# A change to a kernel

A Trainium2 kernel in Tile. Each change is traced through the code before it is run; then its result is given, and at the end why.

## The inputs

From the reference program:

~~~python
D_MODEL = 1024
BATCH = 1
SEQ = 1024
DEPTH = 2
N_A_LAYERS = DEPTH // 2
N_B_LAYERS = DEPTH - N_A_LAYERS
SSM_WIDTH = D_MODEL
GROUP = 16
N_GROUPS = SSM_WIDTH // GROUP
STATE = 64
DT_MIN = 1e-3
DT_MAX = 1e-1
N_HEADS = 16
HEAD_DIM = D_MODEL // N_HEADS
ATTN_WIDTH = N_HEADS * HEAD_DIM
Q_BLOCK = 128
EPS = 1e-6
kernel_name = "yoco_s5_fox_adaln_hybrid"
_drawn_inputs = setup_inputs
def setup_inputs(seed: int = 0) -> dict:
    key = jax.random.key(seed)
    ks = iter(jax.random.split(key, 40))
    f32 = jnp.float32
    def nrm(shape, scale):
        return scale * jax.random.normal(next(ks), shape, f32)
    D, E, G, P, NA, NB = D_MODEL, SSM_WIDTH, N_GROUPS, STATE, N_A_LAYERS, N_B_LAYERS
    AW, H = ATTN_WIDTH, N_HEADS
    inp = {}
    inp['x'] = nrm((BATCH, SEQ, D), 1.0)
    inp['c'] = nrm((BATCH, D), 1.0)
    inp['a_norm_g'] = 1.0 + nrm((NA, D), 0.02)
    inp['a_mod_w'] = nrm((NA, D, 3 * D), 0.5 * D ** -0.5)
    inp['a_mod_b'] = nrm((NA, 3 * D), 0.02)
    inp['a_w_in'] = nrm((NA, D, 2 * E), D ** -0.5)
    inp['a_log_dt'] = jax.random.uniform(next(ks), (NA, G), f32, math.log(DT_MIN), math.log(DT_MAX))
    inp['a_A_re'] = -0.5 + nrm((NA, G, P), 0.01)
    inp['a_A_im'] = math.pi * jnp.broadcast_to(jnp.arange(P, dtype=f32), (NA, G, P)) + nrm((NA, G, P), 0.01)
    inp['a_B_re'] = nrm((NA, G, P, GROUP), (2 * GROUP) ** -0.5)
    inp['a_B_im'] = nrm((NA, G, P, GROUP), (2 * GROUP) ** -0.5)
    inp['a_C_re'] = nrm((NA, G, GROUP, P), 0.5)
    inp['a_C_im'] = nrm((NA, G, GROUP, P), 0.5)
    inp['a_D'] = nrm((NA, E), 1.0)
    inp['a_w_glu'] = nrm((NA, E, E), E ** -0.5)
    inp['a_b_glu'] = nrm((NA, E), 0.02)
    inp['a_w_out'] = nrm((NA, E, D), E ** -0.5)
    inp['kv_norm_g'] = 1.0 + nrm((D,), 0.02)
    inp['kv_mod_w'] = nrm((D, 2 * D), 0.5 * D ** -0.5)
    inp['kv_mod_b'] = nrm((2 * D,), 0.02)
    inp['kv_w'] = nrm((D, 2 * AW + H), D ** -0.5)
    inp['kv_f_bias'] = jax.random.uniform(next(ks), (H,), f32, 1.0, 4.0)
    inp['k_norm_g'] = 1.0 + nrm((HEAD_DIM,), 0.02)
    inp['b_norm_g'] = 1.0 + nrm((NB, D), 0.02)
    inp['b_mod_w'] = nrm((NB, D, 3 * D), 0.5 * D ** -0.5)
    inp['b_mod_b'] = nrm((NB, 3 * D), 0.02)
    inp['b_w_in'] = nrm((NB, D, 2 * AW), D ** -0.5)
    inp['q_norm_g'] = 1.0 + nrm((NB, HEAD_DIM), 0.02)
    inp['b_w_out'] = nrm((NB, AW, D), AW ** -0.5)
    return inp
def setup_inputs(seed=0):
    import zlib
    import numpy as np
    out = dict(_drawn_inputs(seed))
    spreads = {}
    factors = {'a_norm_g': 8.0,
     'a_mod_b': 7.971,
     'a_A_re': 8.0,
     'a_b_glu': 8.0,
     'kv_norm_g': 8.0,
     'kv_mod_b': 8.0,
     'k_norm_g': 8.0,
     'b_norm_g': 8.0,
     'b_mod_b': 7.332,
     'q_norm_g': 8.0}
    for name, (base, spread) in spreads.items():
        noise = np.random.default_rng([zlib.crc32(name.encode()), seed]).standard_normal(out[name].shape)
        drawn = base * np.exp(spread * noise) if base else spread * noise
        out[name] = jnp.asarray(drawn.astype(out[name].dtype))
    for name, factor in factors.items():
        out[name] = (out[name] * factor).astype(out[name].dtype)
    return out
~~~

## The kernel

This version passes the check below. Parts that the changes do not touch are left out, as marked.

~~~python
import itertools
import math
from contextlib import ExitStack
import numpy as np
import concourse.bass as bass
import concourse.tile as tile
from concourse import mybir
from concourse.bass_utils import run_bass_kernel_spmd
from concourse.masks import make_identity
F32 = mybir.dt.float32
F32R = mybir.dt.float32r
BF16 = mybir.dt.bfloat16
AF = mybir.ActivationFunctionType
ALU = mybir.AluOpType
PSUM = bass.MemoryType.PSUM
DRAM = bass.MemoryType.DRAM
P = 128
D = 1024
KT = D // P
L = 1024
NG = 64
GC = 16
NS = 64
TC = 8
NCH = L // TC
NH = 16
HD = 64
HL = L // 2
# ... lines 29 to 32 left out
U_FIRST = 4
# ... lines 34 to 40 left out
def trunk(tc, a, out):
    nc = tc.nc
    V, S, G, T, Q = nc.vector, nc.scalar, nc.gpsimd, nc.tensor, nc.sync
    top = ExitStack()
    with top:
# ... lines 46 to 48 left out
        dram = top.enter_context(tc.tile_pool(name="dram", bufs=1, space=DRAM))
        pj = top.enter_context(tc.tile_pool(name="pj", bufs=2, space=PSUM))
        modx = ExitStack()
        modp = modx.enter_context(tc.tile_pool(name="modp", bufs=2, side="right"))
        def ctile(shape, nm, dt=F32):
            return cst.tile(shape, dt, name=nm, tag=nm)
        ident = ctile([P, P], "ident")
# ... lines 56 to 64 left out
        Q.dma_start(out=c_b, in_=a["c"].broadcast_to([P, D]))
        Q.dma_start(out=vecs, in_=a["vecs"])
        vec, at0 = {}, 0
        for nm, w in (("a_g", 8), ("kv_g", 8), ("b_g", 8), ("b_glu", 8), ("kg", 1), ("qg", 1), ("modb", 64)):
# ... lines 69 to 71 left out
        def weight_strip(src, shape, l_eng=None, pool=None):
            raw = (pool or wpool).tile(shape, F32, name="w_raw", tag="w_raw", bufs=2 if pool else 1)
            Q.dma_start(out=raw, in_=src)
            hi = wpool.tile(shape, F32R, name="w_hi", tag="w_hi")
            lo = wpool.tile(shape, F32R, name="w_lo", tag="w_lo")
            split(raw, hi, lo, None, l_eng)
            return hi, lo
# ... lines 79 to 85 left out
        def split(x, hi, lo, h_eng=None, l_eng=None):
            copy_on(h_eng or S, hi, x)
            (l_eng or V).tensor_tensor(out=lo, in0=x, in1=hi.bitcast(F32), op=ALU.subtract)
        def act_tiles(more=0):
            return [[[apool.tile([P, HL + more * i], F32R, name=f"a{p}{k}_{i}", tag=f"a{p}{k}_{i}") for i in range(2)]
                     for k in range(KT)] for p in "HL"]
        def project_part(ps, w, act, half, ks, k0=0, k1=KT - 1):
# ... lines 93 to 100 left out
            ps = [pj.tile([P, HL], F32, name=f"pj_{nm}{i}", tag="pj") for i in range(2)]
# ... lines 102 to 124 left out
        def neg2_rsqrt(v, r, ps, o):
# ... lines 126 to 129 left out
            V.tensor_tensor(out=v, in0=v, in1=r, op=ALU.mult)
            V.scalar_tensor_tensor(out=o, in0=v, scalar=-3.0, in1=r, op0=ALU.add, op1=ALU.mult)
        def modulated(x, k, i, s, sh, act, pool=None, l_eng=None):
            sl = slice(HL * i, HL * i + HL)
            h = pool.tile([P, HL], F32, name="hmod", tag="hmod", bufs=2) if pool else x[k][:, sl]
            S.activation(act[0][k][i], x[k][:, sl], AF.Identity, scale=s[:, k:k + 1], bias=sh[:, k:k + 1])
            V.tensor_scalar(out=h, in0=x[k][:, sl], scalar1=s[:, k:k + 1], scalar2=sh[:, k:k + 1], op0=ALU.mult, op1=ALU.add)
            (l_eng or V).tensor_tensor(out=act[1][k][i], in0=h, in1=act[0][k][i].bitcast(F32), op=ALU.subtract)
        z_d = dram.tile([D, 2, HL], F32, name="z_d", tag="z_d")
        u_d = dram.tile([D, TC, NCH], F32, name="u_d", tag="u_d")
        y_d = dram.tile([KT, P, 8 * NCH], F32, name="y_d", tag="y_d")
        def y_rows(e):
            return y_d[e].rearrange("(i c) (g k) -> (c g) i k", c=GC, k=NCH)
        l0 = ExitStack()
        with l0:
            s5 = l0.enter_context(tc.tile_pool(name="s5", bufs=1, reuse_waits="tile"))
            x0x = ExitStack()
            xp = x0x.enter_context(tc.tile_pool(name="xp", bufs=1, reuse_waits="tile"))
            pj0 = x0x.enter_context(tc.tile_pool(name="pj0", bufs=1, space=PSUM, reuse_waits="tile"))
            tmp = x0x.enter_context(tc.tile_pool(name="s5tmp", bufs=1, reuse_waits="tile"))
            are = tmp.tile([P, NG], F32, name="are")
            aim = tmp.tile([P, NG], F32, name="aim")
            ldt = tmp.tile([NG, 1], F32, name="ldt")
            S.dma_start(out=ldt, in_=a["log_dt"])
            for hh in range(2):
# ... lines 155 to 165 stand in the diff
            sg_pm = halves("sg_pm", 1.0, -1.0)
            sg_mp = halves("sg_mp", -1.0, 1.0)
            tpi = halves("tpi", 2 * PI_LO, -2 * PI_LO)
            hpi = halves("hpi", math.pi / 2, math.pi / 2)
            e32 = float(np.float32(math.e))
            ecorr = (math.e - e32) / e32
            ebase = tmp.tile([P, NG], F32, name="ebase")
            G.memset(ebase, e32)
            def exp_exact(o, y, t, base):
                G.tensor_tensor(out=o, in0=base, in1=y, op=ALU.pow)
                V.tensor_scalar(out=t, in0=y, scalar1=ecorr, scalar2=1.0, op0=ALU.mult, op1=ALU.add)
                mul(o, o, t)
            dt1 = tmp.tile([NG, 1], F32, name="dt1")
            dt1t = tmp.tile([NG, 1], F32, name="dt1t")
            exp_exact(dt1, ldt, dt1t, ebase[0:NG, 0:1])
            ddt = tmp.tile([NG, NG], F32, name="ddt")
            V.tensor_scalar(out=ddt, in0=ident[0:NG, 0:NG], scalar1=dt1, scalar2=None, op0=ALU.mult)
            onest = tmp.tile([NG, P], F32, name="onest")
            G.memset(onest, 1.0)
            dps = pj0.tile([P, NG], F32, name="dps", tag="dps")
            T.matmul(dps[:, 0:NG], onest, ddt, start=True, stop=True)
            dt = tmp.tile([P, NG], F32, name="dt")
            V.tensor_copy(out=dt, in_=dps[:, 0:NG])
            t0 = tmp.tile([P, NG], F32, name="t0")
            mag = tmp.tile([P, NG], F32, name="mag")
            adt = tmp.tile([P, NG], F32, name="adt")
            adt1 = tmp.tile([P, NG], F32, name="adt1")
            mul(adt, are, dt)
            exp_exact(mag, adt, adt1, ebase)
            q2 = q2x = modp.tile([P, L], F32, name="q2x", tag="q2x", bufs=1)
            biz = ctile([P, KT], "biz")
            act = act_tiles(2)
            w01 = [None] * 2
            s_a, sc1, ga = (ctile([P, 8], nm) for nm in ("s_a", "sc1", "ga"))
            V.tensor_scalar(out=sc1, in0=vec["modb"][:, 8:16], scalar1=1.0, scalar2=None, op0=ALU.add)
            V.tensor_scalar(out=ga, in0=vec["a_g"], scalar1=-0.5, scalar2=None, op0=ALU.mult)
            u01 = [[pj0.tile([P, HL], F32, name=f"u{e}_{c}", tag=f"u{e}_{c}") for c in range(2)] for e in range(2)]
            def mod_tile(n):
                mw = xp.tile([P, D], F32, name="mwx", tag="xw", bufs=7)
                d = Q.dma_start(out=mw, in_=a["modw"][n])
                gemv(mw, n)
                return d
            CH = ((0, 0, 512), (1, 0, 256), (1, 256, 514))
            TOK = (0, 512, 768)
            def in_part(ps, w, c, ks):
# ... lines 211 to 218 stand in the diff
            mps = [pj.tile([P, HL], F32, name=f"msx{i}", tag="pj") for i in range(2)]
            for k in range(KT):
                mod_tile(8 + k)
                xt = xp.tile([P, L], F32, name="xt", tag="xw", bufs=7)
                Q.dma_start(out=xt, in_=a["xT"][:, k, :])
                if k < 2:
                    w01[k] = weight_strip(a["a_w_in"][k], [P, KT, P])
                V.scalar_tensor_tensor(out=s_a[:, k:k + 1], in0=mod[:, 8 + k:9 + k], scalar=sc1[:, k:k + 1], in1=ga[:, k:k + 1],
                                       op0=ALU.add, op1=ALU.mult)
                for i in range(2):
                    hi, xs = act[0][k][i][:, 0:HL], xt[:, HL * i:HL * i + HL]
                    S.activation(hi, xs, AF.Copy, scale=s_a[:, k:k + 1])
                    V.scalar_tensor_tensor(out=act[1][k][i][:, 0:HL], in0=xs, scalar=s_a[:, k:k + 1], in1=hi.bitcast(F32),
                                           op0=ALU.mult, op1=ALU.subtract)
                sq = xp.tile([P, L], F32, name="sqx", tag="sqx", bufs=2)
                sq_end = S.activation(sq, xt, AF.Square).ins
                for i in range(2):
                    T.matmul(mps[i], onesm, sq[:, HL * i:HL * i + HL], start=(k == 0), stop=(k == KT - 1))
            for k in range(KT):
                for e in range(2):
                    for c in range(2):
                        in_part(u01[e][c], w01[e], c, (k,))
            raw2 = wpool.tile([P, KT, P], F32, name="w_raw", tag="w_raw", bufs=1)
            Q.dma_start(out=raw2, in_=a["a_w_in"][2])
            w2 = [xp.tile([P, KT, P], F32R, name=f"w2{i}", tag=f"w2{i}") for i in range(2)]
            split(raw2, *w2)
            for k in range(KT):
                last_mod = mod_tile(k)
                hi, b = act[0][k][1][:, HL:], vec["modb"][:, k:k + 1]
                m = mod[:, k:k + 1].broadcast_to([P, 2])
                S.activation(hi, m, AF.Identity, bias=b)
                last_lo = V.scalar_tensor_tensor(out=act[1][k][1][:, HL:], in0=m, scalar=b, in1=hi.bitcast(F32),
                                                 op0=ALU.add, op1=ALU.subtract).ins
            with tc.issue_after(sq_end):
                S.preload_act_table_set("natural_log_exp_and_others")
            vx = xp.tile([P, L], F32, name="vx")
# ... lines 255 to 310 stand in the diff
            mul(th[:, 0], aim, dt)
            for i in range(1, 8):
                S.activation(th[:, i], th[:, 0], AF.Copy, scale=float(4 << i))
            ta, tb = (tmp.tile([P, 8, NG], F32, name=f"ang{i}") for i in range(2))
            V.tensor_scalar(out=ta, in0=th, scalar1=1.0 / (2 * math.pi), scalar2=MAGIC, op0=ALU.mult, op1=ALU.add)
            V.tensor_scalar(out=ta, in0=ta, scalar1=MAGIC, scalar2=None, op0=ALU.subtract)
            c1 = 6.28125
            c2 = float(np.float32(np.round((2 * math.pi - c1) * 2 ** 22) / 2 ** 22))
            c3 = 2 * math.pi - c1 - c2
            for cc in (c1, c2, c3):
                V.scalar_tensor_tensor(out=th, in0=ta, scalar=-cc, in1=th, op0=ALU.mult, op1=ALU.add)
            V.tensor_scalar(out=th[:, 0], in0=th[:, 0], scalar1=PI_LO, scalar2=-PI_LO, op0=ALU.min, op1=ALU.max)
            V.scalar_tensor_tensor(out=tb[:, 0], in0=th[:, 0], scalar=-1.0, in1=th[:, 0], op0=ALU.mult, op1=ALU.max)
            sn, cs = ta[:, 0], tb[:, 0]
            S.activation(sn, th[:, 0], AF.Sin)
            S.activation(cs, tb[:, 0], AF.Sin, scale=-1.0, bias=hpi)
            turn = ta
            S.activation(turn[:, 1:], th[:, 1:], AF.Copy, scale=1.0 / (2 * math.pi))
            turn = [turn[:, i + 1].unsqueeze(2) for i in range(7)]
            ylo = s5.tile([P, NG, 16], F32, name="ylo", tag="ylo")
            xhi = s5.tile([P, NG, 8], F32, name="xhi", tag="xhi")
            S.activation(ylo[:, :, 0:1], turn[0], AF.Copy, scale=-1.0)
            G.memset(ylo[:, :, 1:2], 0.0)
            G.memset(xhi[:, :, 0:1], 0.0)
            S.activation(xhi[:, :, 1:2], turn[4], AF.Copy)
            for t, m, i in ((ylo, 2, 1), (ylo, 4, 2), (ylo, 8, 3), (xhi, 2, 5), (xhi, 4, 6)):
                tt(t[:, :, m:2 * m], t[:, :, 0:m], turn[i].broadcast_to([P, NG, m]), ALU.add)
# ... lines 338 to 347 stand in the diff
                tt(orr, u, w, ALU.subtract, eng)
                mul(u, xr, yi, eng)
                mul(w, xi, yr, eng)
                tt(oi, u, w, ALU.add, eng)
            pu = tmp.tile([P, NG, 8], F32, name="pu")
            pw = tmp.tile([P, NG, 8], F32, name="pw")
            minb = [s5.tile([P, 8, 8, GC], F32, name="minb0")]
# ... lines 355 to 369 stand in the diff
            mul(dec, dec, dec)
            den = tmp.tile([P, NG], F32, name="den")
            cr = tmp.tile([P, NG], F32, name="cr")
            ci = tmp.tile([P, NG], F32, name="ci")
            nr = tmp.tile([P, NG], F32, name="nr")
            mul(den, are, are)
# ... lines 376 to 391 stand in the diff
            with tc.issue_after(last_mod.ins):
# ... lines 393 to 529 stand in the diff
                return t.rearrange("p (j k) -> p j k", j=TC)
            def kj(t):
                return t.rearrange("p (k j) -> p j k", j=TC)
            def split_part(y, k, i):
                S.activation(jk(act[0][k][i]), part(y, i), AF.Copy)
                V.tensor_tensor(out=jk(act[1][k][i]), in0=part(y, i), in1=jk(act[0][k][i].bitcast(F32)), op=ALU.subtract)
# ... lines 536 to 542 stand in the diff
            for i in range(2):
                for k in range(KT - 1):
                    split_part(yls[k], k, i)
            for i in range(2):
                split_part(yls[KT - 1], KT - 1, i)
            wg = [weight_strip(a["a_w_glu"][e], [P, KT, P], V) for e in range(2)]
            psg = project_late(wg[0], act, "g0_")
        x1_d = dram.tile([D, L], F32, name="x1_d", tag="x1_d")
        mwp = modx.enter_context(tc.tile_pool(name="mwp", bufs=2, side="right", reuse_waits="tile"))
        lx = ExitStack()
        xnp = lx.enter_context(tc.tile_pool(name="xnp", bufs=1, side="right", reuse_waits="tile"))
        x1 = [xnp.tile([P, L], F32, name=f"x1_{k}", tag=f"x1_{k}") for k in range(KT)]
        l0b = ExitStack()
        wvx = ExitStack()
        with l0b:
            ypx = ExitStack()
            yp = ypx.enter_context(tc.tile_pool(name="yp", bufs=1, reuse_waits="tile"))
            wk = l0b.enter_context(tc.tile_pool(name="wk", bufs=2, side="right", reuse_waits="tile"))
            yd = {}
            q2p = yp.tile([P, 2, TC, 64], F32, name="q2p")
            S.activation(q2p, q2x.rearrange("p (h k j) -> p h j k", h=2, j=TC), AF.Copy)
            yt = [yp.tile([P, TC, NCH], F32, name=f"yt{k}", tag=f"yt{k}") for k in range(KT)]
            for e, i in [(e, i) for e in range(KT - 2) for i in range(2)] + [(e, i) for i in range(2) for e in (KT - 2, KT - 1)]:
                if i == 0 and e >= 2:
                    wg.append(weight_strip(a["a_w_glu"][e], [P, KT, P], V, wk))
# ... lines 568 to 590 left out
            wv = wvx.enter_context(tc.tile_pool(name="wv", bufs=2, reuse_waits="tile"))
            psa = top.enter_context(tc.tile_pool(name="psa", bufs=3, space=PSUM, side="right", reuse_waits="tile"))
            psb = top.enter_context(tc.tile_pool(name="psb", bufs=3, space=PSUM, side="right", reuse_waits="tile"))
# ... lines 594 to 621 left out
                    mps = pj.tile([P, HL], F32, name=f"ms1_{i}", tag="pj")
# ... lines 623 to 632 left out
        with l1a:
            hp = l1a.enter_context(tc.tile_pool(name="hp", bufs=2, reuse_waits="tile"))
# ... lines 635 to 657 left out
            def token_tile(w, t, nv=256):
                wh, wl = w
                ps = psa.tile([P, 512], F32, name="tkps", tag="psa")
                i, c0 = t // 4, P * (t % 4)
                n = 0
                for k in range(KT):
                    hh, ll = act[0][k][i][:, c0:c0 + P], act[1][k][i][:, c0:c0 + P]
# ... lines 665 to 704 left out
            def forget_gates():
                last = 0.0
                for i in range(2):
# ... lines 708 to 717 left out
                    V.tensor_tensor_scan(out=ft, data0=one_t[0:NH].broadcast_to([NH, HL]), data1=fa,
                                         initial=last, op0=ALU.mult, op1=ALU.add)
# ... lines 720 to 723 left out
            for j, job in enumerate(("v0", "v2", "k0", "k2", "q0", "q2")):
                kind, n0 = job[0], int(job[1])
                if job == "q0":
# ... lines 727 to 737 left out
                    at0 = top.enter_context(tc.tile_pool(name="at0", bufs=2, side="right", reuse_waits="tile"))
# ... lines 739 to 759 left out
        op = top.enter_context(tc.tile_pool(name="op", bufs=1, reuse_waits="tile"))
        o_t += [op.tile([P, L], F32, name=f"o_t{e}", tag=f"o_t{e}") for e in range(2, KT)]
        at_ = top.enter_context(tc.tile_pool(name="at", bufs=2, reuse_waits="tile"))
        msk = at0.tile([P, P], BF16, name="msk", tag="msk", bufs=1)
        G.memset(msk, 0.0)
        G.affine_select(out=msk, in_=msk, compare_op=ALU.is_ge, fill=BIG, base=0, pattern=[[-1, P]], channel_multiplier=1)
        idb = at0.tile([P, P], BF16, name="idb", tag="idb", bufs=1)
        V.tensor_copy(out=idb, in_=ident)
# ... lines 768 to 785 left out
                    ps = pj.tile([P, HL], F32, name=f"zb{p}_{i}", tag="pj")
# ... lines 787 to 821 left out
        def values(n, hd, c, prs):
# ... lines 823 to 828 left out
            for b0 in range(0, nb, 4):
# ... lines 830 to 844 left out
                for b in range(b0, b1):
                    T.matmul(ov, vhl[:, b, :], pth[:, b - b0, :], start=(b == 0), stop=False)
                    end = T.matmul(ov, vhl[:, b, :], ptl[:, b - b0, :], start=False, stop=(b == nb - 1)).ins
# ... lines 848 to 865 left out
        wf, parked, act2, done = {}, {}, [], set((k, 0) for k in range(KT - 2))
# ... lines 867 to 938 left out
        ps = f_tile(0, 1)
# ... lines 940 to 943 left out
        for e in range(2, KT):
            for i in range(int(e < F_ROWS), 2):
                final(project(wf_(e), act2, i, f"f{e}_{i}"), e, i)
def pack(inp):
    f = {k: np.asarray(v) for k, v in inp.items()}
    def strips(w, n=P):
        m = w.shape[1]
        return w.reshape(KT, P, m // n, n).transpose(2, 1, 0, 3)
    def cols(v):
        return v.reshape(-1, P).T
    perm = np.arange(D).reshape(KT, 8, GC).transpose(0, 2, 1).reshape(-1)
    f["a_w_in"] = np.concatenate([f["a_w_in"][:, :, 0:D], f["a_w_in"][:, :, D:][:, :, perm]], 2)
    f["a_w_glu"] = f["a_w_glu"][:, perm][:, :, perm]
    f["a_b_glu"] = f["a_b_glu"][:, perm]
    f["a_w_out"] = f["a_w_out"][:, perm]
    modw = np.concatenate([f["a_mod_w"][0].T, f["kv_mod_w"].T, f["b_mod_w"][0].T], 0)
    modb = np.concatenate([f["a_mod_b"][0], f["kv_mod_b"], f["b_mod_b"][0]])
    d = dict(
        xT=f["x"][0].T.reshape(KT, P, L).transpose(1, 0, 2),
        c=f["c"].reshape(1, D),
        modw=modw.reshape(64, P, D),
        vecs=np.concatenate([cols(f["a_norm_g"][0]), cols(f["kv_norm_g"]), cols(f["b_norm_g"][0]), cols(f["a_b_glu"][0]),
                             np.concatenate([f["k_norm_g"]] * 2).reshape(P, 1),
                             np.concatenate([f["q_norm_g"][0]] * 2).reshape(P, 1), cols(modb)], 1),
        f_bias=f["kv_f_bias"].reshape(NH, 1),
# ... lines 969 to 975 stand in the diff
        kv_wf=strips(f["kv_w"][:, 2 * D:], NH)[0],
        b_wz=strips(f["b_w_in"][0][:, D:]), b_w_out=strips(f["b_w_out"][0]),
    )
    return {k: np.ascontiguousarray(v) for k, v in d.items()}
def kernel(**inputs):
    import concourse.bacc as bacc
    arrays = pack(inputs)
    nc = bacc.Bacc("TRN2", target_bir_lowering=False, num_devices=1)
    aps = {k: nc.dram_tensor(k, v.shape, mybir.dt.from_np(v.dtype), kind="ExternalInput").ap() for k, v in arrays.items()}
    out = nc.dram_tensor("out_0_dram", (D, L), F32, kind="ExternalOutput").ap()
    with tile.TileContext(nc, schedule_with_timeline_sim=True) as tc:
        trunk(tc, aps, out)
    r = run_bass_kernel_spmd(nc, [arrays], core_ids=[0])
    return np.ascontiguousarray(np.asarray(r.results[0]["out_0_dram"]).T).reshape(1, L, D)
~~~

## The check

Each version is built for the chip and then run in the instruction-level simulator with its race detector on. The run must end, and the outputs must be finite and agree with the reference within bounds. A version can fail by a data race, a semaphore race, a deadlock, NaN or inf, wrong values, a read of memory that it has not written, or a refusal by the build. The simulator fills memory that was never written with NaN and refuses most reads of bytes that still belong to an earlier tile. Tile gives a tile its slot at its first write; tiles of one tag take their slots in the order in which the code first writes them, while other ready work may be reordered; a deadlock over slots is found when the kernel is built.

## Change 1, to the kernel above

~~~diff
--- before.py
+++ after.py
@@ -155,11 +155,11 @@
                 S.dma_start(out=are[64 * hh:64 * hh + 64], in_=a["A_re"])
                 S.dma_start(out=aim[64 * hh:64 * hh + 64], in_=a["A_im"])
             def tt(o, x, y, op, eng=V):
-                eng.tensor_tensor(out=o, in0=x, in1=y, op=op)
+                return eng.tensor_tensor(out=o, in0=x, in1=y, op=op).ins
             def mul(o, x, y, eng=V):
-                tt(o, x, y, ALU.mult, eng)
+                return tt(o, x, y, ALU.mult, eng)
             def halves(nm, top_v, bot_v):
-                t = s5.tile([P, 1], F32, name=nm, tag=nm)
+                t = (tmp if nm[0] == "s" else s5).tile([P, 1], F32, name=nm, tag=nm)
                 G.memset(t[0:64], top_v)
                 G.memset(t[64:128], bot_v)
                 return t
@@ -211,8 +211,9 @@
                 i, c0, c1 = CH[c]
                 for k in ks:
                     for n, (wt, at) in enumerate(((0, 0), (0, 1), (1, 0))):
-                        T.matmul(ps[:, 0:c1 - c0], w[wt][:, k, :], act[at][k][i][:, c0:c1],
-                                 start=(k == 0 and n == 0), stop=(k == KT - 1 and n == 2))
+                        m = T.matmul(ps[:, 0:c1 - c0], w[wt][:, k, :], act[at][k][i][:, c0:c1],
+                                     start=(k == 0 and n == 0), stop=(k == KT - 1 and n == 2)).ins
+                return m
             wu = pj.tile([P, HL], F32, name="wu", tag="pj")
             for _ in range(18):
                 T.matmul(wu[:, 0:P], onesm, onesm, start=True, stop=True)
@@ -255,56 +256,54 @@
             for i in range(2):
                 sl = slice(HL * i, HL * i + HL)
                 neg2_rsqrt(vx[:, sl], q2[:, sl], mps[i], q2[:, sl])
-            def in_chunks(w, nm, bi, done=None, order=(2, 0, 1)):
-                for c in order:
-                    if done and c < 2:
-                        ps = done[c]
-                    else:
-                        ps = pj.tile([P, HL], F32, name=f"{nm}_{c}", tag="pj")
-                        in_part(ps, w, c, range(KT))
-                    n = 512 if c == 0 else 256
-                    if c == 2:
-                        V.tensor_copy(out=bi, in_=ps[:, n:n + 1])
-                    yield TOK[c], n, ps
-            def u_norm(ps, t0_, n):
-                et = s5.tile([P, HL], F32, name="et", tag="et", bufs=4)
-                V.tensor_tensor(out=et[:, 0:n], in0=ps[:, 0:n], in1=q2[:, t0_:t0_ + n], op=ALU.mult)
+            def chunk(w, c, nm):
+                ps = pj.tile([P, HL], F32, name=f"{nm}_{c}", tag="pj")
+                return ps, in_part(ps, w, c, range(KT))
+            def width(c):
+                return 512 if c == 0 else 256
+            def u_norm(ps, c, pool=None):
+                et = (pool or s5).tile([P, HL], F32, name="et", tag="et", bufs=2 if pool else 3)
+                n = width(c)
+                V.tensor_tensor(out=et[:, 0:n], in0=ps[:, 0:n], in1=q2[:, TOK[c]:TOK[c] + n], op=ALU.mult)
                 return et
-            def u_out(ut, et, t0_, n, bi):
-                S.activation(ut[:, :, t0_ // TC:(t0_ + n) // TC].rearrange("p j k -> p k j"),
-                             et[:, 0:n].rearrange("p (k j) -> p k j", j=TC), AF.Identity, bias=bi)
-            def u_strip(e, w=None, done=None, ets=None):
+            def u_strip(e, w=None, done=(), ets=()):
                 w = w or weight_strip(a["a_w_in"][e], [P, KT, P])
                 ut = s5.tile([P, TC, NCH], F32, name="ut", tag="ut")
                 bi = s5.tile([P, 1], F32, name="bi", tag="bi", bufs=3)
-                for t0_, n, ps in in_chunks(w, f"u{e}", bi, done, (2,) if ets else (2, 0, 1)):
-                    u_out(ut, u_norm(ps, t0_, n), t0_, n, bi)
-                for x in ets or ():
-                    u_out(ut, *x, bi)
-                Q.dma_start(out=u_d[P * e:P * e + P], in_=ut)
+                for c in (2, 0, 1):
+                    et, m = None, None
+                    if c < 2 and ets:
+                        et = ets[c]
+                    else:
+                        ps, m = (done[c], None) if c < 2 and done else chunk(w, c, f"u{e}")
+                        if c == 2:
+                            V.tensor_copy(out=bi, in_=ps[:, 256:257])
+                        et = u_norm(ps, c)
+                    n, k0 = width(c), TOK[c] // TC
+                    S.activation(ut[:, :, k0:k0 + n // TC].rearrange("p j k -> p k j"),
+                                 et[:, 0:n].rearrange("p (k j) -> p k j", j=TC), AF.Identity, bias=bi)
+                    if c == 1:
+                        Q.dma_start(out=u_d[P * e:P * e + P], in_=ut)
+                    yield m
+            def z_strip(e):
+                w = weight_strip(a["a_w_in"][8 + e], [P, KT, P], l_eng=V)
+                ez = [s5.tile([P, TC, 64], F32, name=f"ez{i}", tag="et", bufs=3) for i in range(2)]
+                for c in (2, 0, 1):
+                    ps, m = chunk(w, c, f"z{e}")
+                    if c == 2:
+                        V.tensor_copy(out=biz[:, e:e + 1], in_=ps[:, 256:257])
+                    n, i, k0 = width(c), TOK[c] // HL, TOK[c] % HL // TC
+                    S.activation(ez[i][:, :, k0:k0 + n // TC].rearrange("p j k -> p k j"),
+                                 ps[:, 0:n].rearrange("p (k j) -> p k j", j=TC), AF.Copy)
+                    if k0 == 0:
+                        Q.dma_start(out=z_d[P * e:P * e + P, i], in_=ez[i].rearrange("p j k -> p (j k)"))
+                    yield m
             u2 = []
             for c in range(2):
-                ps = pj.tile([P, HL], F32, name=f"u2_{c}", tag="pj")
-                in_part(ps, w2, c, range(KT))
-                n = 512 - 256 * c
-                u2.append((u_norm(ps, TOK[c], n), TOK[c], n))
-            def z_strips(*es):
-                for e in es:
-                    w = weight_strip(a["a_w_in"][8 + e], [P, KT, P], l_eng=V)
-                    ez = [s5.tile([P, TC, 64], F32, name=f"ez{i}", tag="et", bufs=4) for i in range(2)]
-                    for t0_, n, ps in in_chunks(w, f"z{e}", biz[:, e:e + 1]):
-                        i, k0 = t0_ // HL, t0_ % HL // TC
-                        S.activation(ez[i][:, :, k0:k0 + n // TC].rearrange("p j k -> p k j"),
-                                     ps[:, 0:n].rearrange("p (k j) -> p k j", j=TC), AF.Copy)
-                        if k0 == 0:
-                            Q.dma_start(out=z_d[P * e:P * e + P, i], in_=ez[i].rearrange("p j k -> p (j k)"))
+                u2.append(u_norm(chunk(w2, c, "u2")[0], c, xp))
             for e in range(U_FIRST):
-                if e < 2:
-                    u_strip(e, w01[e], u01[e])
-                elif e == 2:
-                    u_strip(e, w2, None, u2)
-                else:
-                    u_strip(e)
+                for _ in u_strip(e, *((w01[e], u01[e]) if e < 2 else (w2, (), u2) if e == 2 else ())):
+                    pass
             gate = ExitStack()
             gate.enter_context(tc.issue_after(last_lo))
             th = tmp.tile([P, 8, NG], F32, name="th")
@@ -338,10 +337,10 @@
             gate.close()
             def st(nm, w=NG):
                 return s5.tile([P, w], F32, name=nm, tag=nm)
-            pwr = s5.tile([P, NG, 9], F32, name="pwr")
-            pwi = s5.tile([P, NG, 9], F32, name="pwi")
-            mul(pwr[:, :, 1], mag, cs)
-            mul(pwi[:, :, 1], mag, sn)
+            pwr = s5.tile([P, NG, 8], F32, name="pwr")
+            pwi = s5.tile([P, NG, 8], F32, name="pwi")
+            mul(pwr[:, :, 0], mag, cs)
+            mul(pwi[:, :, 0], mag, sn)
             def cmul(orr, oi, xr, xi, yr, yi, u, w, eng=V):
                 mul(u, xr, yr, eng)
                 mul(w, xi, yi, eng)
@@ -355,15 +354,14 @@
             G.memset(minb[0], 0.0)
             for m in (1, 2, 4):
                 sh = [P, NG, m]
-                cmul(pwr[:, :, m + 1:2 * m + 1], pwi[:, :, m + 1:2 * m + 1],
-                     pwr[:, :, 1:m + 1], pwi[:, :, 1:m + 1],
-                     pwr[:, :, m:m + 1].broadcast_to(sh), pwi[:, :, m:m + 1].broadcast_to(sh),
+                cmul(pwr[:, :, m:2 * m], pwi[:, :, m:2 * m], pwr[:, :, 0:m], pwi[:, :, 0:m],
+                     pwr[:, :, m - 1:m].broadcast_to(sh), pwi[:, :, m - 1:m].broadcast_to(sh),
                      pu[:, :, 0:m], pw[:, :, 0:m])
             rvr = s5.tile([P, NG, 7], F32, name="rvr")
             rvi = s5.tile([P, NG, 7], F32, name="rvi")
             for j in range(7):
-                S.activation(rvr[:, :, j], pwr[:, :, 7 - j], AF.Copy)
-                S.activation(rvi[:, :, j], pwi[:, :, 7 - j], AF.Copy)
+                S.activation(rvr[:, :, j], pwr[:, :, 6 - j], AF.Copy)
+                S.activation(rvi[:, :, j], pwi[:, :, 6 - j], AF.Copy, scale=sg_mp)
             dec = st("dec")
             mul(dec, mag, mag)
             mul(dec, dec, dec)
@@ -376,16 +374,18 @@
             mul(t0, aim, aim)
             tt(den, den, t0, ALU.add)
             V.reciprocal(out=den, in_=den)
-            V.tensor_scalar(out=nr, in0=pwr[:, :, 1], scalar1=-1.0, scalar2=None, op0=ALU.add)
+            V.tensor_scalar(out=nr, in0=pwr[:, :, 0], scalar1=-1.0, scalar2=None, op0=ALU.add)
             mul(cr, nr, are)
-            mul(t0, pwi[:, :, 1], aim)
+            mul(t0, pwi[:, :, 0], aim)
             tt(cr, cr, t0, ALU.add)
             mul(cr, cr, den)
-            mul(ci, pwi[:, :, 1], are)
+            mul(ci, pwi[:, :, 0], are)
             mul(t0, nr, aim)
             tt(ci, ci, t0, ALU.subtract)
             mul(ci, ci, den)
-            bb = s5.tile([P, NG, GC], F32, name="bb", tag="bb")
+            bb1 = s5.tile([P, NG + 1, GC], F32, name="bb", tag="bb")
+            bb = bb1[:, 0:NG]
+            G.memset(bb1[:, NG], 0.0)
             bbs = s5.tile([P, NG, GC], F32, name="bbs", tag="bbs")
             x1m = s5.tile([P, NG, GC], F32, name="x1m", tag="x1m")
             x2m = s5.tile([P, NG, GC], F32, name="x2m", tag="x2m")
@@ -393,137 +393,196 @@
                 for o, i0, i1 in ((bb, "B_re", "B_im"), (bbs, "B_im", "B_re"), (x1m, "C_re", "C_im"), (x2m, "C_im", "C_re")):
                     Q.dma_start(out=o[0:64], in_=a[i0])
                     Q.dma_start(out=o[64:128], in_=a[i1])
-            S.activation(bbs, bbs, AF.Copy, scale=sg_mp)
             S.activation(x1m, x1m, AF.Copy, scale=sg_pm)
             S.activation(x2m, x2m, AF.Copy, scale=-1.0)
+            cis = tmp.tile([P, NG], F32, name="cis")
+            S.activation(cis, ci, AF.Copy, scale=sg_mp)
             shb = [P, NG // 2, GC]
-            pb, pbs = (t.rearrange("p g m -> p (g m)").rearrange("p (g c) -> p g c", c=GC) for t in (pu, pw))
             for gs in (slice(0, 32), slice(32, 64)):
-                crb, cib = (t[:, gs].unsqueeze(2).broadcast_to(shb) for t in (cr, ci))
-                mul(pb, bb[:, gs], cib)
-                mul(pbs, bbs[:, gs], cib)
+                crb, cib = (t[:, gs].unsqueeze(2).broadcast_to(shb) for t in (cr, cis))
+                mul(bbs[:, gs], bbs[:, gs], cib)
                 mul(bb[:, gs], bb[:, gs], crb)
-                tt(bb[:, gs], bb[:, gs], pbs, ALU.add)
-                mul(bbs[:, gs], bbs[:, gs], crb)
-                tt(bbs[:, gs], bbs[:, gs], pb, ALU.subtract)
-            dsk = s5.tile([GC, NG], F32, name="dsk")
+                tt(bb[:, gs], bb[:, gs], bbs[:, gs], ALU.add)
+                for hh in range(2):
+                    S.dma_start(out=bbs[64 * hh:64 * hh + 64, gs], in_=bb[64 - 64 * hh:128 - 64 * hh, gs])
+            dsk = s5.tile([P, 2 * KT], F32, name="dsk")
             with tc.issue_after(last_mod.ins):
                 Q.dma_start(out=fb_t, in_=a["f_bias"])
                 Q.dma_start(out=dsk, in_=a["D"])
+            idg = s5.tile([P, GC], F32, name="idg")
+            V.tensor_reduce(out=idg, in_=ident.rearrange("p (q r) -> p r q", r=32)[:, 0:GC], op=ALU.add, axis=mybir.AxisListType.X)
             x0x.close()
             s5ps = l0.enter_context(tc.tile_pool(name="s5ps", bufs=1, space=PSUM, reuse_waits="tile"))
             sbm = l0.enter_context(tc.tile_pool(name="sbm", bufs=2, reuse_waits="tile"))
             sb = l0.enter_context(tc.tile_pool(name="sb", bufs=2, reuse_waits="tile"))
             minb.append(sbm.tile([P, 8, 8, GC], F32, name="minb1", tag="minb1", bufs=1))
             G.memset(minb[1], 0.0)
-            def s5_tables(e):
-                cT, sT = (sb.tile([P, 8, NCH], F32, name=nm, tag=nm) for nm in ("cT", "sT"))
+            dT = sb.tile([P, 8, NCH], F32, name="dT", tag="dT", bufs=1)
+            G.memset(dT[:, :, 0:1], 0.0)
+            def big(nm, bufs=2):
+                return sb.tile([P, 8, NCH], F32, name=nm, tag=nm, bufs=bufs)
+            def swap_halves(o, x, q=S):
+                for hh in range(2):
+                    q.dma_start(out=o[64 * hh:64 * hh + 64], in_=x[64 - 64 * hh:128 - 64 * hh])
+            def tables(e, st):
+                cT, sT = st["tab"] = big("cT", 1), big("sT", 1)
                 n8 = slice(8 * e, 8 * e + 8)
                 sh = [P, 8, 8, 16]
                 tt(sT.rearrange("p g (x y) -> p g x y", y=16), xhi[:, n8].unsqueeze(3).broadcast_to(sh),
                    ylo[:, n8].unsqueeze(2).broadcast_to(sh), ALU.add)
                 V.tensor_scalar(out=cT, in0=sT, scalar1=MAGIC, scalar2=-MAGIC, op0=ALU.add, op1=ALU.add)
-                tt(sT, sT, cT, ALU.subtract)
+                end = tt(sT, sT, cT, ALU.subtract)
                 S.activation(cT, sT, AF.Abs)
                 S.activation(cT, cT, AF.Sin, scale=-2 * PI_LO, bias=hpi)
                 S.activation(sT, sT, AF.Sin, scale=tpi)
-                return cT, sT
-            def s5_matrices(e):
+                return end
+            def products(e, hb, st):
+                if hb == 0:
+                    st["moa"] = sbm.tile([P, 8, 9, GC], F32, name="moa", tag="moa")
+                    dd = st["dd"] = sbm.tile([P, 2, GC], F32, name="dd", tag="dd", bufs=1)
+                    sh = [P, 2, GC]
+                    mul(dd, dsk[:, 2 * e:2 * e + 2].unsqueeze(2).broadcast_to(sh), idg.unsqueeze(1).broadcast_to(sh))
+                    st["min"] = sbm.tile([P, 8, P], F32, name="min_", tag="min_", bufs=1)
+                moa = st["moa"]
+                gs = slice(8 * e + 4 * hb, 8 * e + 4 * hb + 4)
+                ls = slice(4 * hb, 4 * hb + 4)
+                wm = st["wm"] = sbm.tile([P, 4, GC, TC], F32, name="wm", tag="wm", bufs=1)
+                tm = sbm.tile([P, 4, GC, 7], F32, name="tm", tag="tm", bufs=1)
+                w7 = wm[:, :, :, 0:7]
+                S.activation(wm[:, :, :, 7], bb[:, gs], AF.Copy)
+                S.activation(moa[:, ls, 0], x1m[:, gs], AF.Copy)
+                sh = [P, 4, GC, 7]
+                mul(w7, bb[:, gs].unsqueeze(3).broadcast_to(sh), rvr[:, gs].unsqueeze(2).broadcast_to(sh))
+                mul(tm, bbs[:, gs].unsqueeze(3).broadcast_to(sh), rvi[:, gs].unsqueeze(2).broadcast_to(sh))
+                tt(w7, w7, tm, ALU.add)
+                sh = [P, 4, 8, GC]
+                tm2 = sbm.tile([P, 4, 8, GC], F32, name="tm2", tag="tm", bufs=1)
+                mul(moa[:, ls, 1:], x1m[:, gs].unsqueeze(2).broadcast_to(sh), pwr[:, gs].unsqueeze(3).broadcast_to(sh))
+                mul(tm2, x2m[:, gs].unsqueeze(2).broadcast_to(sh), pwi[:, gs].unsqueeze(3).broadcast_to(sh))
+                return tt(moa[:, ls, 1:], moa[:, ls, 1:], tm2, ALU.add)
+            def turn_in(hb, st):
+                ps = s5ps.tile([P, 4, P], F32, name="pin", tag="pin", bufs=1)
+                for g in range(4):
+                    end = T.transpose(out=ps[:, g, :], in_=st["wm"][:, g].rearrange("p c j -> p (c j)"), identity=ident).ins
+                S.activation(st["min"][:, 4 * hb:4 * hb + 4], ps, AF.Copy)
+                return end
+            def taps(e, hb, st):
+                if hb == 0:
+                    st["pk"] = s5ps.tile([P, 2, P], F32, name="pk", tag="pk", bufs=1)
+                pk = st["pk"]
+                with tc.issue_after(st["pk0"]) if hb else ExitStack():
+                    for q in range(4):
+                        g = 8 * e + 4 * hb + q
+                        T.matmul(pk[32 * q:32 * q + 32, hb, :], bb1[:, g:g + 2].rearrange("p g c -> p (g c)"),
+                                 st["moa"][:, 4 * hb + q, 0:8].rearrange("p m c -> p (m c)"), start=True, stop=False)
+                    st["pk0"] = T.matmul(pk[:, hb, 0:GC], ident, st["dd"][:, hb], start=False, stop=True).ins
+                return st["pk0"]
+            def toeplitz(e, st):
+                pk = st["pk"]
                 kev = sbm.tile([GC, 8, 8, GC], F32, name="kev", tag="kev", bufs=1)
-                moa = sbm.tile([P, 8, 9, GC], F32, name="moa", tag="moa")
-                min_ = sbm.tile([P, 8, P], F32, name="min_", tag="min_", bufs=1)
-                ga_ = slice(8 * e, 8 * e + 8)
-                dd = sbm.tile([GC, 8, GC], F32, name="dd", tag="dd")
-                shd = [GC, 8, GC]
-                mul(dd, dsk[:, ga_].unsqueeze(2).broadcast_to(shd), ident[0:GC, 0:GC].unsqueeze(1).broadcast_to(shd))
-                for hb in range(2):
-                    g0 = 8 * e + 4 * hb
-                    gs = slice(g0, g0 + 4)
-                    ls = slice(4 * hb, 4 * hb + 4)
-                    wm = sbm.tile([P, 4, GC, TC], F32, name="wm", tag="wm", bufs=1)
-                    tm = sbm.tile([P, 4, GC, TC], F32, name="tm", tag="tm", bufs=1)
-                    w7, t7 = wm[:, :, :, 0:7], tm[:, :, :, 0:7]
-                    S.activation(wm[:, :, :, 7], bb[:, gs], AF.Copy)
-                    sh = [P, 4, GC, 7]
-                    mul(w7, bb[:, gs].unsqueeze(3).broadcast_to(sh), rvr[:, gs].unsqueeze(2).broadcast_to(sh))
-                    mul(t7, bbs[:, gs].unsqueeze(3).broadcast_to(sh), rvi[:, gs].unsqueeze(2).broadcast_to(sh))
-                    tt(w7, w7, t7, ALU.add)
-                    sh = [P, 4, 8, GC]
-                    tm2 = sbm.tile([P, 4, 8, GC], F32, name="tm2", tag="tm", bufs=1)
-                    S.activation(moa[:, ls, 0], x1m[:, gs], AF.Copy)
-                    mul(moa[:, ls, 1:], x1m[:, gs].unsqueeze(2).broadcast_to(sh), pwr[:, gs, 1:].unsqueeze(3).broadcast_to(sh))
-                    mul(tm2, x2m[:, gs].unsqueeze(2).broadcast_to(sh), pwi[:, gs, 1:].unsqueeze(3).broadcast_to(sh))
-                    tt(moa[:, ls, 1:], moa[:, ls, 1:], tm2, ALU.add)
-                    ps = s5ps.tile([P, 4, P], F32, name="pin", tag="pk", bufs=2)
-                    for g in range(4):
-                        T.transpose(out=ps[:, g, :], in_=wm[:, g].rearrange("p c j -> p (c j)"), identity=ident)
-                    S.activation(min_[:, ls], ps, AF.Copy)
-                    pk = s5ps.tile([P, 4, P], F32, name="pk", tag="pk", bufs=2)
-                    for g in range(4):
-                        T.matmul(pk[0:GC, g, :], bb[:, g0 + g], moa[:, 4 * hb + g, 0:8].rearrange("p m c -> p (m c)"),
-                                 start=True, stop=True)
-                    S.activation(kev[:, ls, 1:8].rearrange("c g m d -> c g (m d)"), pk[0:GC, :, GC:P], AF.Copy)
-                    tt(kev[:, ls, 0, :], pk[0:GC, :, 0:GC], dd[:, ls], ALU.add)
+                for q in range(4):
+                    S.activation(kev[:, q:8:4].rearrange("c h m d -> c h (m d)"), pk[32 * q:32 * q + GC], AF.Copy)
                 mi = minb[e % 2]
                 for j in range(8):
                     Q.dma_start(out=mi[j:P:8, :, j:8, :], in_=kev[:, :, 0:8 - j, :])
-                return moa, min_, mi
-            def swap_halves(o, x, q=S):
-                for hh in range(2):
-                    q.dma_start(out=o[64 * hh:64 * hh + 64], in_=x[64 - 64 * hh:128 - 64 * hh])
-            def s5_run(e, mats, tabs):
-                moa, min_, mi = mats
-                cT, sT = tabs
-                uu = sb.tile([P, 8, NCH], F32, name="uu", tag="uu")
-                loaded.append(Q.dma_start(out=uu, in_=u_d[P * e:P * e + P].rearrange("(g c) j k -> (c j) g k", c=GC)).ins)
-                def big(nm, bufs=1):
-                    return sb.tile([P, 8, NCH], F32, name=nm, tag=nm, bufs=bufs)
+            def load_u(e, st):
+                st["uu"] = sb.tile([P, 8, NCH], F32, name="uu", tag="uu")
+                loaded.append(Q.dma_start(out=st["uu"], in_=u_d[P * e:P * e + P].rearrange("(g c) j k -> (c j) g k", c=GC)).ins)
+            def states_in(e, st):
                 v1, v2 = big("v1"), big("v2")
+                st["v"] = v1, v2
                 for hb in range(2):
                     vp_ = s5ps.tile([P, 4, P], F32, name="vps", tag="vps", bufs=2)
                     for g in range(4):
-                        T.matmul(vp_[:, g, :], min_[:, 4 * hb + g, :], uu[:, 4 * hb + g, :], start=True, stop=True)
+                        end = T.matmul(vp_[:, g, :], st["min"][:, 4 * hb + g, :], st["uu"][:, 4 * hb + g, :], start=True, stop=True).ins
                     S.activation(v1[:, 4 * hb:4 * hb + 4], vp_, AF.Copy)
                 swap_halves(v2, v1)
+                return end
+            def scan(e, st):
+                (v1, v2), (cT, sT) = st.pop("v"), st["tab"]
                 n1 = NCH - 1
-                r1 = big("r1", 2)
+                S.activation(dT[:, :, 1:], dec[:, 8 * e:8 * e + 8].unsqueeze(2).broadcast_to([P, 8, n1]), AF.Copy)
+                r1 = st["r1"] = big("r1")
                 G.memset(r1[:, :, 0:1], 0.0)
                 mul(r1[:, :, 1:], cT[:, :, 1:], v1[:, :, 0:n1])
                 mul(v2[:, :, 0:n1], sT[:, :, 1:], v2[:, :, 0:n1])
                 tt(r1[:, :, 1:], r1[:, :, 1:], v2[:, :, 0:n1], ALU.add)
-                r2, r3 = big("v1"), big("v2")
-                for g in range(8):
-                    V.tensor_tensor_scan(out=r2[:, g, :], data0=dec[:, 8 * e + g:8 * e + g + 1].broadcast_to([P, NCH]),
-                                         data1=r1[:, g, :], initial=0.0, op0=ALU.mult, op1=ALU.add)
+                r2, r3 = st["r"] = big("v1"), big("v2")
+                end = V.tensor_tensor_scan(out=r2.rearrange("p g k -> p (g k)"), data0=dT.rearrange("p g k -> p (g k)"),
+                                           data1=r1.rearrange("p g k -> p (g k)"), initial=0.0, op0=ALU.mult, op1=ALU.add).ins
                 swap_halves(r3, r2, Q)
-                mul(cT, cT, r2)
+                return end
+            def rotate_back(st):
+                (r2, r3), (cT, sT), r1 = st.pop("r"), st.pop("tab"), st["r1"]
+                mul(r1, cT, r2)
                 mul(sT, sT, r3)
-                tt(cT, cT, sT, ALU.subtract)
-                yb = big("r1", 2)
+                return tt(r1, r1, sT, ALU.subtract)
+            def states_out(e, st):
+                r1, moa, uu, mi = st["r1"], st["moa"], st["uu"], minb[e % 2]
+                yb = big("r1")
                 for hb in range(2):
                     py = s5ps.tile([P, 4, P], F32, name="py", tag="py", bufs=2)
                     for g in range(4):
                         gg = 4 * hb + g
                         T.matmul(py[:, g, :], mi[:, gg].rearrange("p i c -> p (i c)"), uu[:, gg, :], start=True, stop=False)
-                        T.matmul(py[:, g, :], moa[:, gg, 1:9].rearrange("p i c -> p (i c)"), cT[:, gg, :], start=False, stop=True)
+                        end = T.matmul(py[:, g, :], moa[:, gg, 1:9].rearrange("p i c -> p (i c)"), r1[:, gg, :],
+                                       start=False, stop=True).ins
                     S.activation(yb[:, 4 * hb:4 * hb + 4], py, AF.Gelu_apprx_tanh)
                 G.dma_start(out=y_d[e], in_=yb.rearrange("p g k -> p (g k)"))
-            mats, tabs, loaded = {}, {}, []
-            for o in ("T0 T1 M0 U4 R0 M1 U5 R1 T2 T3 M2 U6 R2 M3 U7 Z0 R3 T4 T5 M4 Z1 R4 M5 Z2 R5 T6 T7 M6 Z3 R6 M7 Z4 R7 Z5 Z67").split():
-                e = int(o[1])
-                if o[0] == "U":
-                    u_strip(e)
-                elif o[0] == "Z":
-                    z_strips(*map(int, o[1:]))
-                elif o[0] == "T":
-                    with tc.high_priority():
-                        tabs[e] = s5_tables(e)
-                elif o[0] == "M":
-                    with tc.high_priority():
-                        mats[e] = s5_matrices(e)
-                else:
-                    with tc.high_priority():
-                        s5_run(e, mats.pop(e), tabs.pop(e))
+                st.clear()
+                return end
+            loaded, sts, order = [], [{} for _ in range(KT + 2)], [None, None]
+            strips = itertools.chain(*[u_strip(e) for e in range(U_FIRST, KT)], *[z_strip(e) for e in range(KT)])
+            def behind(i):
+                return ExitStack() if order[i] is None else tc.issue_after(order[i])
+            def ve(f, *xs):
+                with behind(0):
+                    order[0] = f(*xs)
+            def te(f, *xs):
+                with behind(1):
+                    order[1] = f(*xs)
+            def unit(n=1):
+                for _ in range(n):
+                    te(lambda: next(strips, order[1]))
+            load_u(0, sts[0])
+            unit(2)
+            ve(products, 0, 0, sts[0])
+            te(turn_in, 0, sts[0])
+            te(taps, 0, 0, sts[0])
+            unit()
+            ve(products, 0, 1, sts[0])
+            te(turn_in, 1, sts[0])
+            te(taps, 0, 1, sts[0])
+            te(states_in, 0, sts[0])
+            unit()
+            ve(tables, 0, sts[0])
+            toeplitz(0, sts[0])
+            ve(products, 1, 0, sts[1])
+            unit()
+            for e in range(KT):
+                a_, b_, c_ = sts[e:e + 3]
+                more = e + 1 < KT
+                ve(scan, e, a_)
+                unit()
+                if more:
+                    load_u(e + 1, b_)
+                    te(turn_in, 0, b_)
+                    te(taps, e + 1, 0, b_)
+                    unit(2)
+                    ve(products, e + 1, 1, b_)
+                    te(turn_in, 1, b_)
+                    te(taps, e + 1, 1, b_)
+                    te(states_in, e + 1, b_)
+                ve(rotate_back, a_)
+                if more:
+                    toeplitz(e + 1, b_)
+                    ve(tables, e + 1, b_)
+                if e % 2 == 0 or not more:
+                    unit(1 if more else 2)
+                if e + 2 < KT:
+                    ve(products, e + 2, 0, c_)
+                te(states_out, e, a_)
+            unit(99)
             def part(t, i):
                 return t[:, :, 64 * i:64 * i + 64]
             def jk(t):
@@ -536,7 +595,7 @@
             act = act_tiles()
             yls = []
             for k in range(KT):
-                pool, tag = ((s5, "bb"), (s5, "bbs"), (s5, "x1m"), (s5, "x2m"), (sbm, "kev"), (s5, "ut"), (sb, "uu"), (sb, "uu"))[k]
+                pool, tag = ((s5, "bb"), (s5, "bbs"), (s5, "x1m"), (s5, "x2m"), (sbm, "min_"), (s5, "ut"), (sb, "uu"), (sb, "uu"))[k]
                 yls.append(pool.tile([P, TC, NCH], F32, name=f"yl{k}", tag=tag, bufs=2 if tag == "uu" else 1))
                 with tc.issue_after(loaded[-1]):
                     last_y = Q.dma_start(out=yls[k], in_=y_rows(k)).ins
@@ -969,7 +1028,7 @@
         A_re=f["a_A_re"][0].T, A_im=f["a_A_im"][0].T, log_dt=f["a_log_dt"][0].reshape(NG, 1),
         B_re=f["a_B_re"][0].transpose(1, 0, 2), B_im=f["a_B_im"][0].transpose(1, 0, 2),
         C_re=f["a_C_re"][0].transpose(2, 0, 1), C_im=f["a_C_im"][0].transpose(2, 0, 1),
-        D=f["a_D"].reshape(NG, GC).T,
+        D=np.pad(f["a_D"].reshape(KT, 2, 4, GC).transpose(2, 3, 0, 1), ((0, 0), (0, 32 - GC), (0, 0), (0, 0))).reshape(P, 2 * KT),
         a_w_in=strips(f["a_w_in"][0]), a_w_glu=strips(f["a_w_glu"][0]), a_w_out=strips(f["a_w_out"][0]),
         kvq_w=np.concatenate([strips(f["kv_w"][:, D:2 * D], 256), strips(f["kv_w"][:, 0:D], 256),
                               strips(f["b_w_in"][0][:, 0:D], 256)], 0),
~~~

### Trace

1. Hunks in order.
 - `tt`/`mul` return `.ins`; `halves` puts `sg_pm` and `sg_mp` in `tmp`.
 - `in_part` returns its last matmul.
 - Strips become generators. `et` has 3 slots in `s5` and 2 in `xp`.
 - `pwr`/`pwi` lose index 0 (9 to 8 wide); `rvi` carries the sign.
 - `bb1` gains a 65th group; `bbs` is made by DMA; `dsk` is [128,16]; `idg` is new.
 - The S5 loop is split into stages chained by `issue_after`. PSUM tags are `pin`, `pk`, `vps`, `py`.
 - `yls[4]` takes tag `min_`; `pack` lays out D anew.

2. Lifetime of `sg_pm`/`sg_mp`. Are they read after `x0x.close()`? Their readers are `rvi[:, :, j]`, `x1m` and `cis`, all printed above the close. `tpi` and `hpi`, which `tables` reads later, start with t and h and stay in `s5`.

3. Strips.
 - For e=0, `u_strip(0, w01[0], u01[0])`: c=2 goes to `chunk`, `bi` is copied, and c=0 and 1 take `done[c]`. For e=2, `done=()` and `ets=u2`, so c=2 is computed and c=0, 1 use the `xp` tiles. For e=3 the arguments are empty and `weight_strip` runs.
 - `ut` columns: c=2 gives k 96..127, c=0 gives 0..63, c=1 gives 64..95. The DMA is issued at c=1, the last, so all 128 are written.
 - `z_strip`: c=2 writes `ez[1]` 32..63, c=0 writes `ez[0]` whole and sends it, c=1 writes `ez[1]` 0..31 and sends it. Complete.
 - For e≥4 every yield carries a real `m`, since `done` is empty. After exhaustion, `next(strips, order[1])` returns the old value.

4. Powers. `pwr[:, :, 0]` is z^1. With m=1, index 1 = z·z; with m=2, indices 2,3 = (z, z^2)·z^2; with m=4, indices 4..7 = z^5..z^8. `rvr[j]` is index 6-j, or z^(7-j), as before. `moa[1:]` multiplies by indices 0..7, eight wide. `nr` and `ci` use index 0. Consistent.

5. Signs.
 - The old `bbs` was [-Bim; Bre]. Now `bbs` is [Bim; Bre], `cis` is [-ci; ci], and the product is [-Bim·ci; Bre·ci]; adding B·cr gives the same `bb`.
 - The swap DMA makes `bbs` = [bb_im; bb_re], unsigned. `rvi` is [-,+]·pwi, so `bbs*rvi` equals the old product. The DMAs overwrite `bbs[:, gs]` after `tt(bb[:, gs], bb[:, gs], bbs[:, gs], ALU.add)` read it; it is the same tile and range, so Tile orders them.

6. D path.
 - `a_D` goes to (e, hb, q, c), then (q, c, e, hb), c padded to 32: row 32q+c, column 2e+hb. `idg[p, r]` sums `ident[p, 32q+r]`, which is 1 when p%32 = r, r<16. So `dd[32q+c, hb, d]` = D·δ(c,d), and padding rows are zero.
 - Old `kev[...,0,:]` added D in tap 0; the `ident` matmul adds `dd` to columns 0:16, which are tap 0.

7. `taps` and written bits.
 - `pk` is [128,2,128] fp32, 1 KiB, one bank. For hb=0 the four matmuls write partitions 0-31, 32-63, 64-95, 96-127, each with `start=True`; as the Trainium skill's PSUM page states, this clears the bank only over the quadrants written, so they do not harm each other. Each sets columns 0..127.
 - The `ident` matmul with `start=False` then adds on columns 0..15 in all quadrants. Can it run before one of the four? It overlaps each in bytes, so the tracked dependency orders it last.
 - For hb=1 the new starts clear the bits of hb=0's columns. Could that fall between hb=0's writes and its `ident` add? `with tc.issue_after(st["pk0"]) if hb else ExitStack():` puts them behind that add, and the same page has matmuls starting and completing in program order. The data stays.
 - No matmul that writes columns 16..127 has `stop=True`; on hardware that is harmless, since that page states that last_mm has no observable effect there.

8. Initialised operands for those matmuls. `bb1[:, g:g+2]` at g=63 reads group 64: `G.memset(bb1[:, NG], 0.0)` wrote it. Rows 32q+16..31 of `pk` hold the neighbour's product and `toeplitz` reads only `pk[32 * q:32 * q + GC]`. `kev[:, q:8:4]` is [16,2,128] and so is the source; g=4hb+q matches. A start at partition 96 is a legal column tile.

9. PSUM space. `pj` 2 + `pin` 1 + `pk` 1 + `vps` 2 + `py` 2 = 8 banks. Exactly full; the old count was also 2+2+2+2.

10. Scan over groups. `dT[:, :, 0]` is zeroed once and `r1[:, :, 0]` each trip, so at every group boundary the flattened scan gives 0·prev+0 = 0, the same as the old per-group start. Columns 1..127 get `dec`. The write to `dT` in trip e+1 waits for the scan of e as a tracked WAR.

11. Slots and the two chains; can they lock?
 - V chain: products(e+1,0), scan(e), products(e+1,1), rotate_back(e), tables(e+1), products(e+2,0), scan(e+1). PE chain: turn_in/taps/states_in(e+1), then states_out(e).
 - `moa` has 2 slots. products(2,0) takes the slot of moa(0), whose last reader is states_out(0), written afterwards in the code. That is a wait of V on later-traced PE work. states_out(0) needs rotate_back(0), ahead in the V chain, plus `uu`, `mi` and earlier PE work; units use V outside the chain. Nothing there needs products(2,0), so there is no cycle. The release depends on all accessors, whatever the trace order.
 - `cT`/`sT` (1 slot): tables(e+1) follows rotate_back(e). `v1` (2): v(0), r(0), v(1) frees on scan(0). `r1` (2): r1(1) frees on states_out(0), traced before scan(1). `min_` (1): turn_in(e+1) after states_in(e). `pk` (1): toeplitz(e) is traced before taps(e+1). `uu` (2): load_u(2) in trip 1 follows states_out(0).
 - Last trip, e=7: `more` is false; rotate_back, `unit(2)`, states_out. `sts[7:10]` has three entries.

12. `minb`. toeplitz(e+1) writes `minb[(e+1)%2]`, last read by states_out(e-1), traced earlier. kev's one slot waits for its eight DMAs.

13. u data before load. By trip 0's end 9 units have run (u4..u6), and by trip 1's end 12, so u7 is in `u_d`. load_u(4) comes in trip 3.

14. SBUF. The S5 phase: `sb` goes from 10 to 11 tiles of 4 KiB, +4096; `dd` 1024 to 128, -896; `s5` loses about 2.6 KiB (`et` -2048, `pwr`/`pwi` -512, `dsk` -192). Net about +0.5 KiB. The earlier phase gains 4 KiB in `xp` and 0.31 KiB in `tmp` against the same loss. The pools `wpool`, `apool` and `cst` are left out, so no total can be formed.

15. Late reuse: `yls[4]` on `min_` is 4 KiB against 4 KiB; `yls[0]` on `bb` is 4096 in a 4160 slot. Both wait for the old tile's readers.

16. No printed line yields a fault. The riskiest access is the shared `pk` bank with its second round of starts, closed by `tc.issue_after(st["pk0"])`; next comes the `moa` slot in products(e+2,0), closed by the independence of states_out(e). The forecast is a pass, with the unseen SBUF total as the residual doubt.

Verdict before the run: it passes the check (chance of passing: 82 in 100).

### Result

The version passed the check. It also gave the right result on a Trainium2 chip.

## Why change 1 passed

A near version read memory that it had not written, or went out of bounds:

~~~text
RuntimeError: Attempt to read data for psum tensor pk_2572 (id: 92) accessed memory that's potentially conflicting with
  - pk_2360 (line 468, 
~~~

From that version to this one (the hunks that bear on the fault; 3 others are left out):

~~~diff
--- before.py
+++ after.py
@@ -384,5 +384,7 @@
             tt(ci, ci, t0, ALU.subtract)
             mul(ci, ci, den)
-            bb = s5.tile([P, NG, GC], F32, name="bb", tag="bb")
+            bb1 = s5.tile([P, NG + 1, GC], F32, name="bb", tag="bb")
+            bb = bb1[:, 0:NG]
+            G.memset(bb1[:, NG], 0.0)
             bbs = s5.tile([P, NG, GC], F32, name="bbs", tag="bbs")
             x1m = s5.tile([P, NG, GC], F32, name="x1m", tag="x1m")
@@ -462,17 +464,20 @@
                 ps = s5ps.tile([P, 4, P], F32, name="pin", tag="pin", bufs=1)
                 for g in range(4):
-                    T.transpose(out=ps[:, g, :], in_=st["wm"][:, g].rearrange("p c j -> p (c j)"), identity=ident)
+                    end = T.transpose(out=ps[:, g, :], in_=st["wm"][:, g].rearrange("p c j -> p (c j)"), identity=ident).ins
                 S.activation(st["min"][:, 4 * hb:4 * hb + 4], ps, AF.Copy)
+                return end
             def taps(e, hb, st):
                 if hb == 0:
                     st["pk"] = s5ps.tile([P, 2, P], F32, name="pk", tag="pk", bufs=1)
-                for q in range(4):
-                    g = 8 * e + 4 * hb + q
-                    n = 32 if g + 1 < NG else GC
-                    T.matmul(st["pk"][32 * q:32 * q + n, hb, :], bb[:, g:g + n // GC].rearrange("p g c -> p (g c)"),
-                             st["moa"][:, 4 * hb + q, 0:8].rearrange("p m c -> p (m c)"), start=True, stop=True)
+                pk = st["pk"]
+                with tc.issue_after(st["pk0"]) if hb else ExitStack():
+                    for q in range(4):
+                        g = 8 * e + 4 * hb + q
+                        T.matmul(pk[32 * q:32 * q + 32, hb, :], bb1[:, g:g + 2].rearrange("p g c -> p (g c)"),
+                                 st["moa"][:, 4 * hb + q, 0:8].rearrange("p m c -> p (m c)"), start=True, stop=False)
+                    st["pk0"] = T.matmul(pk[:, hb, 0:GC], ident, st["dd"][:, hb], start=False, stop=True).ins
+                return st["pk0"]
             def toeplitz(e, st):
                 pk = st["pk"]
-                T.matmul(pk[:, :, 0:GC], ident, st["dd"], start=False, stop=True, skip_group_check=True)
                 kev = sbm.tile([GC, 8, 8, GC], F32, name="kev", tag="kev", bufs=1)
                 for q in range(4):
~~~

The shared `pk` bank is the likeliest place to break: `T.matmul(pk[:, hb, 0:GC], ident, st["dd"][:, hb], start=False, stop=True)` accumulates over all 128 partitions, so every row it touches must already be this tile's.

In the near version `n = 32 if g + 1 < NG else GC` makes g=63 write only partitions 96..111 of `hb`=1. The later `ident` matmul then accumulates on 112..127, which that `pk` never wrote. The message reports a read of one `pk` tile conflicting with an earlier `pk`. It names the pair, `pk_2572` and `pk_2360`, but not their trips; g=63 occurs only at e=7, so by the printed lines that is the only trip that leaves such rows. The 65th group in `bb1`, zeroed by `G.memset(bb1[:, NG], 0.0)`, lets every product cover 32 rows.

The deciding rule, that bytes still belonging to an earlier tile may not be read, comes from the checker and its message.

The near version also added `dd` to both halves after the second round of starts. By the Trainium skill's PSUM page those starts clear the first half's written bits, so that add would overwrite tap 0 there. Now each half gets its `ident` add in `taps`, before the next start.

The trace in hindsight. Step 7 carries the forecast: starts clear bits per bank and quadrant, and each half's `ident` add precedes the next round. Step 8 names the zeroed group 64 read at g=63, though only as an initialised operand. It does not say that the full 32-row write is what lets a 128-partition accumulate stay inside the tile. The counts hold on recount: 8 banks, 9 and 12 units, 11 `sb` tiles. Step 14 rested on left-out pools; the pass settles that space doubt and the slot-cycle doubt of step 11 for the build.

To carry over. When a `start=False` matmul spans more partitions than the matmuls that opened its PSUM tile, check the last group's row count, and check that no later start in the same bank and quadrant falls before that add.
